# A change to a kernel

A Trainium2 kernel in raw Bass. Each change is traced through the code before it is run; then its result is given, and at the end why.

## The inputs

From the reference program:

~~~python
D_MODEL = 1024
BATCH = 1
SEQ = 512
DEPTH = 2
DEC_BATCH = 8
DEC_SEQ = 16
PAST_LEN = 256
CHUNK = 64
CONV_W = 4
EPS = 1e-6
SSD_HEADS = 16
SSD_HEAD_DIM = 64
SSD_INNER = SSD_HEADS * SSD_HEAD_DIM
SSD_GROUPS = 2
SSD_STATE = 64
SSD_CONV_DIM = SSD_INNER + 2 * SSD_GROUPS * SSD_STATE
LRU_WIDTH = 1024
LRU_BLOCKS = 16
LRU_BLOCK_DIM = LRU_WIDTH // LRU_BLOCKS
LRU_C = 8.0
PEER_HEADS = 8
PEER_KEYS = 128
PEER_EXPERTS = PEER_KEYS * PEER_KEYS
PEER_KEY_DIM = 256
PEER_TOPK = 16
PEER_BLOCK = 128
Z_END = SSD_INNER
XBC_END = Z_END + SSD_CONV_DIM
DT_END = XBC_END + SSD_HEADS
LX_END = DT_END + LRU_WIDTH
LY_END = LX_END + LRU_WIDTH
GS_END = LY_END + D_MODEL
IN_COLS = GS_END + D_MODEL
kernel_name = 'hybrid_ssd_rglru_peer_stream_step'
~~~

The reference program's inputs, by name, type and shape:

~~~text
x_prompt: float32 [1, 512, 1024]
x_sample: float32 [8, 16, 1024]
c_prompt: float32 [1, 1024]
c_sample: float32 [8, 1024]
state_ssd: float32 [2, 8, 16, 64, 64]
state_ssd_conv: float32 [2, 8, 3, 1280]
state_lru: float32 [2, 8, 1024]
state_lru_conv: float32 [2, 8, 3, 1024]
ln1_w: float32 [2, 1024]
ln2_w: float32 [2, 1024]
w_mod: float32 [2, 1024, 6144]
b_mod: float32 [2, 6144]
w_in: float32 [2, 1024, 6416]
ssd_conv_w: float32 [2, 4, 1280]
ssd_conv_b: float32 [2, 1280]
ssd_dt_bias: float32 [2, 16]
ssd_a_log: float32 [2, 16]
ssd_d: float32 [2, 16]
ssd_norm_w: float32 [2, 1024]
lru_conv_w: float32 [2, 4, 1024]
lru_conv_b: float32 [2, 1024]
lru_wa: float32 [2, 16, 64, 64]
lru_ba: float32 [2, 1024]
lru_wx: float32 [2, 16, 64, 64]
lru_bx: float32 [2, 1024]
lru_lambda: float32 [2, 1024]
w_br_ssd: float32 [2, 1024, 1024]
w_br_lru: float32 [2, 1024, 1024]
w_out: float32 [2, 1024, 1024]
peer_wq: float32 [2, 1024, 2048]
peer_k1: float32 [2, 128, 128]
peer_k2: float32 [2, 128, 128]
peer_u: float32 [2, 16384, 1024]
peer_v: float32 [2, 16384, 1024]
final_norm_w: float32 [1024]
~~~

## The kernel

This version passes the check below. Parts that the changes do not touch are left out, as marked.

~~~python
import concourse.bass as bass
from concourse import mybir
from contextlib import ExitStack
F32 = mybir.dt.float32
U32 = mybir.dt.uint32
ALU = mybir.AluOpType
ACT = mybir.ActivationFunctionType
AX = mybir.AxisListType
DEPTH, D, P = 2, 1024, 128
KT = D // P
H = P // 2
SEQ, STREAMS, SLEN = 512, 8, 16
TT = SEQ + STREAMS * SLEN
# ... lines 14 to 20 left out
PICKS = PH * TOPK
BLOCK = 32
BLOCKS = P // BLOCK
UNITS = PICKS
PAIRS = UNITS // 2
QUADS = UNITS // BLOCKS
# ... lines 27 to 29 left out
RING = 8
SLOTS = 4
TILES_E = DEPTH * NT
# ... lines 33 to 36 left out
REGIONS = 2 * DEPTH
# ... lines 38 to 55 left out
BASE = [bases(r % 2) for r in range(REGIONS)]
LENGTH = [BASE[r]["END"] for r in range(REGIONS)]
FINAL = 8
EARLY = 2
def norm_of(n):
    return n + (n >= 2 * EARLY)
def part(n, early):
    if n == 2 * EARLY:
        return (n, 0, 2 * P) if early else (n + 1, 2 * P, 3 * P)
    return norm_of(n), 0, NG[n // 2 % 2]
MOD_AT = {**{c: c for c in range(4)}, **{BASE[0]["X"] + c: 4 + c for c in range(8)}, **{BASE[0]["Z"] + c: 12 + c for c in range(12)}}
SHARE = {"N1": 4, "X": 14, "S": 11, "Z": 18, "LX": 17, "LRU": 24, "M": 17, "OUT": 18, "N2": 3, "Q": 24, "QE": 6}
def share(r, i):
# ... lines 69 to 77 stand in the diff
        return BLOCKS * s - 1, None, p
    e, block, quad, place = segment(s, 2 * p)
    i = 2 * p // length(s)
    past = BLOCKS * s + block - 1 if i > BLOCKS * (passes(s) - 1) or s and i == 0 else None
    after = (s, (block + 1) % BLOCKS) if i + 1 < BLOCKS * passes(s) else (s + 1, 0) if s + 1 < TILES_E else None
    return past, after, place // 2
def plan():
    out = []
    r, start = 0, BASE[0]["Q"] + 14
    fresh = [(0, p) for p in range(PAIRS)]
    for i in range(LENGTH[0]):
        if i >= start:
# ... lines 90 to 93 left out
    def window(pairs, steps, at, till):
        total, past, n = sum(share(*s) for s in steps), 0, 0
# ... lines 96 to 108 left out
    window(first[-14:], [(EARLY, i - BASE[EARLY]["X"]) for i in range(BASE[EARLY]["X"])], 1, 13)
    half = BASE[2]["Q"] + 14
# ... lines 111 to 131 left out
def loads_in(r, i):
    return sum(each for name, count, each in (("X", 10, 1), ("Z", 8, 1), ("LX", 8, 1), ("LRU", 8, 2), ("M", 32, 1), ("OUT", 8, 1), ("Q", 16, 1))
               if 0 <= i - BASE[r][name] < count)
PER = {"zeroed": 2, "sampled": 2, "modset": 3, "zscaled": 8, "xfill": 18, "conved": 18, "tapped": 18, "kept": 18, "xth": 10, "silued": 10, "acb": 2, "ea": 2, "seg": 4, "e": 4, "w": 2, "y": 2, "ys": 2,
       "state": 5, "front": 1, "cb0": 1, "sums": 1, "ydiag": 2, "mdta": 1, "btok": 1, "xdt": 1, "cbm": 1, "ex": 1, "xw": 1, "cw": 1, "stadd": 1,
       "yoff": 8, "sadd": 8, "sadded": 8, "bm": 1, "dtax": 1, "dec": 1, "dece": 1, "ysoff": 1, "stout": 1, "stcopy": 1,
# ... lines 138 to 146 left out
WRITTEN = DEPTH * 256
def same_group(s):
    return s % NT not in (2, 4)
def within(s):
    return sum(1 for u in range(s + 1) if same_group(u))
def choice_at(t):
    return PAIRS * (t - 1) + {1: 30, 4: -12, 6: 30, 9: 20}.get(t, 8)
def choice(s, p):
    for t in (s + 1, s + 2):
        if t < TILES_E and same_group(t - 1) and 0 <= PAIRS * s + p - choice_at(t) <= 28:
            return t, PAIRS * s + p - choice_at(t)
    return None, None
def passes(s):
    return 2 if s in (0, 5, 8) else 1
def length(s):
    return QUADS // passes(s)
def segment(s, u):
# ... lines 164 to 171 stand in the diff
    return sum(1 for u in range(DEPTH) for v in range(8) if (u, v) <= (l, j) and (8 + v) % 5 == (8 + j) % 5)
def chosen(r):
    return PH * sum(COUNT[u % 2] for u in range(r))
def build(nc, a):
    ctx = ExitStack()
    with ctx:
        def sb(name, shape, dt=F32):
            return ctx.enter_context(nc.sbuf_tensor(name, shape, dt))
        def sem(name):
            return ctx.enter_context(nc.semaphore(name))
        gathered = [sem(f"gathered_{n}") for n in range(RING)]
# ... lines 183 to 188 stand in the diff
        consts = sem("consts")
# ... lines 190 to 196 stand in the diff
        def at(name, n, i=0):
            return n * PER[name] + i + 1
        xT = sb("xT", [P, KT, TT])
        hT = sb("hT", [P, KT, TT])
        ring = sb("ring", [P, RING, 2 * D])
        wslot = sb("wslot", [P, SLOTS, D])
        hrow = sb("hrow", [P, 2, D])
        osb = sb("osb", [P, 2, 2 * P])
        blend8 = sb("blend8", [P, KT, BLOCK])
        diag = sb("diag", [P, RING, BLOCK])
        hid, gel, wgt = (sb(n, [P, 2 * RING]) for n in ("hid", "gel", "wgt"))
        picked = sb("picked", [P, 2, BLOCKS, 2, QUADS])
        units = sb("units", [P, 2, BLOCKS, 2, QUADS])
# ... lines 210 to 222 left out
        vec = sb("vec", [P, DEPTH, NV])
        cT = sb("cT", [P, KT, 32])
        modE = sb("modE", [P, DEPTH, 6 * KT, 9])
# ... lines 226 to 229 left out
        after = [sb(f"after{s}", [P, P]) for s in range(2)]
        stream_of = sb("stream_of", [P, STREAMS])
# ... lines 232 to 236 left out
        negA = sb("negA", [P, DEPTH, HEADS])
        lamH = sb("lamH", [P, DEPTH, KT])
        lam2 = sb("lam2", [P, DEPTH, KT])
# ... lines 240 to 266 left out
        def picks_of(s, j):
            return picked[:, s % 2, j % BLOCKS:j % BLOCKS + 2, 0, j // BLOCKS * TOPK:(j // BLOCKS + 1) * TOPK].bitcast(U32)
        def gate_of(s, j):
            return picked[:, s % 2, j % BLOCKS:j % BLOCKS + 2, 1, j // BLOCKS * TOPK:(j // BLOCKS + 1) * TOPK]
        def gates_of(s):
            return picked[:, s % 2, :, 1, :].rearrange("p r (h k) -> p r h k", h=2)
# ... lines 273 to 275 left out
        class Layout:
            def __init__(self, g):
                N = NG[g]
                self.N, self.PN, self.t0, self.nt, self.sample = N, PN[g], T0[g], COUNT[g], g == 1
                self.pad = HIST + self.PN + (STREAMS * (HIST + SLEN) if self.sample else 0)
# ... lines 281 to 289 left out
                self.bm = room(at, 2, STREAMS * NS)
# ... lines 291 to 297 left out
                if self.sample:
                    self.states = room(at + 5504, 5, 512)
# ... lines 300 to 309 left out
            def streams(self, v):
                return v[:, HIST + self.PN:self.pad].rearrange("p (b t) -> p b t", b=STREAMS)
        G = (Layout(0), Layout(1))
# ... lines 313 to 317 left out
        with nc.Block() as block:
            @block.sync
            def _(sp):
                n = 0
                def load(src, size=D):
                    nonlocal n
                    if n >= SLOTS:
                        sp.wait_ge(projected, n - SLOTS + 1)
                    sp.dma_start(wslot[:, n % SLOTS, 0:size], src).then_inc(wready[n % SLOTS], 16)
# ... lines 327 to 329 left out
                def mod_chunk(c):
                    if c >= 4:
                        sp.wait_ge(S["mod_main"], c - 3)
                    sp.dma_start(mod_slab[:, c % 4, :], a["w_modt"].rearrange("l c p k -> p (l c) k")[:, c, :]).then_inc(mod_in[c % 4], 16)
                sp.dma_start(xT[:], a["x_t"].rearrange("p (k t) -> p k t", k=KT)).then_inc(loaded["x"], 16)
                sp.dma_start(cin, a["c_t"].rearrange("p (k s) -> p k s", k=KT)).then_inc(loaded["c"], 16)
                sp.dma_start(vec[:], a["vectors"].rearrange("p (l c) -> p l c", l=DEPTH)).then_inc(loaded["vec"], 16)
                for c in range(4):
                    mod_chunk(c)
                def small_ones(l):
                    if l:
                        sp.wait_ge(S["dt_mm"], 2 * l)
                        sp.wait_ge(S["xfill"], at("xfill", 2 * l - 1, 17))
                        sp.wait_ge(S["scores"], at("scores", 2 * l - 1, 7))
                    sp.dma_start(wdt[:], a["w_dt"].rearrange("p (l c) -> p l c", l=DEPTH)[:, l, :]).then_inc(loaded["wdt"], 16)
                    sp.dma_start(histT[:], a["histories"].rearrange("p (l j c) -> p l j c", l=DEPTH, j=18)[:, l, :, :]).then_inc(loaded["hist"], 16)
                    sp.dma_start(kT[:], a["keys"].rearrange("p (l i k) -> p l i k", l=DEPTH, i=2)[:, l, :, :]).then_inc(loaded["keys"], 16)
                def states(l, loads):
                    lay = G[1]
                    for i in loads:
                        slot = i % 5
                        if i >= 5:
# ... lines 352 to 358 stand in the diff
                def weights():
                    for r in range(REGIONS):
                        l, g = divmod(r, 2)
                        if g == 0:
                            small_ones(l)
                        for j in range(10):
                            yield load(tile(l, TX + j))
                            if r == 0 and j == 3:
                                for c in range(4, 8):
                                    mod_chunk(c)
                            if r == 0 and 4 <= j < 8:
                                mod_chunk(4 + j)
# ... lines 371 to 373 left out
                        for j in range(8):
                            if g and j == 4:
                                states(l, range(13))
# ... lines 377 to 379 left out
                        for j in range(8):
# ... lines 381 to 383 left out
                            if g and j < 3:
                                states(l, (13 + j,))
# ... lines 386 to 388 left out
                        for j in range(8):
                            for first in (TGS, TBS, TGL, TBL):
                                yield load(tile(l, first + j))
                        for j in range(8):
                            yield load(tile(l, TOUT + j))
                        for j in range(16):
                            yield load(tile(l, TWQ + j))
                def spread(s, h):
                    sp.wait_ge(E["ready"], sum(passes(t) for t in range(s)) + h + 1)
                    if s >= 2:
                        sp.wait_ge(E["wgt"], (s - 1) * UNITS)
                    c = slice(h * length(s), (h + 1) * length(s))
# ... lines 401 to 407 stand in the diff
                        next(ahead)
                    t, place = choice(*e) if e else (None, None)
                    if place == 28:
                        spread(t, 0)
# ... lines 412 to 417 stand in the diff
                                spread(TILE0[r], passes(TILE0[r]) - 1)
                for _ in ahead:
                    pass
            @block.gpsimd
            def _(pool):
                n = 0
                def put(ins):
                    nonlocal n
                    ins.then_inc(consts, 1)
                    n += 1
                put(pool.memset(ident[:], 1.0))
                put(pool.memset(ones[:], 1.0))
# ... lines 430 to 439 left out
                                           pattern=[[-1, P]], channel_multiplier=1))
                put(pool.affine_select(out=stream_of[:], in_=stream_of[:], compare_op=ALU.is_ge, fill=0.0, base=0,
                                       pattern=[[-SLEN, STREAMS]], channel_multiplier=1))
                pool.wait_ge(consts, n)
                put(pool.affine_select(out=stream_of[:], in_=stream_of[:], compare_op=ALU.is_ge, fill=0.0,
                                       base=SLEN - 1, pattern=[[SLEN, STREAMS]], channel_multiplier=-1))
                put(pool.affine_select(out=upto[1][:], in_=upto[1][:], compare_op=ALU.is_ge, fill=0.0, base=0,
                                       pattern=[[-SLEN, STREAMS], [0, SLEN]], channel_multiplier=1))
                put(pool.affine_select(out=after[1][:], in_=after[1][:], compare_op=ALU.is_ge, fill=0.0,
                                       base=SLEN - 1, pattern=[[SLEN, STREAMS], [0, SLEN]], channel_multiplier=-1))
                pool.wait_ge(consts, n)
                assert n == CONSTS, n
# ... lines 452 to 464 stand in the diff
                                                bass.IndirectOffsetOnAxis(ap=units[:, s % 2, block, 0, quad:quad + 1].bitcast(U32), axis=0))\
                            .then_inc(gathered[n], 16)
            @block.tensor
            def _(pe):
                def ready(n):
                    pe.wait_ge(wready[n % SLOTS], 16 * (n // SLOTS + 1))
                def project(n, src, out):
                    ready(n)
                    for k in range(KT):
                        last = pe.matmul(out, wslot[:, n % SLOTS, k * P:(k + 1) * P], src(k), start=k == 0, stop=k == KT - 1)
                    last.then_inc(projected, 1)
                def normed(lay):
                    return lambda k: hT[:, k, lay.t0:lay.t0 + lay.N]
                def norm(n, i, squares, early=False):
                    lay = G[n // 2 % 2]
                    m, lo, hi = part(n, early)
                    for k in range(KT):
                        if i == squares[k] + 1:
# ... lines 483 to 486 left out
                            elif k == 0 and n % 2:
# ... lines 488 to 513 left out
                def x_stage(r, i):
                    l, g = divmod(r, 2)
                    lay = G[g]
# ... lines 517 to 533 left out
                    if 0 <= i < 10:
                        if i >= 2:
                            pe.wait_ge(S["xfill"], at("xfill", r, i - 2))
                        elif r:
                            pe.wait_ge(S["q_taken"], at("q_taken", r - 1, 14 + i))
                        project(POS[r, "X"] + i, normed(lay), bank(3 + i % 2)[:, 0:lay.N])
                def front(r, u):
                    l, g = divmod(r, 2)
                    lay, tt = G[g], l * NT + FIRST[g] + u
# ... lines 543 to 569 left out
                def ssd_tile(r, u, i):
                    l, g = divmod(r, 2)
                    lay, tt = G[g], l * NT + FIRST[g] + u
# ... lines 573 to 577 left out
                    if i == 1:
# ... lines 579 to 582 left out
                        elif u == 0:
# ... lines 584 to 587 left out
                        for hh in range(2):
                            for q in range(2):
                                last = pe.matmul(bank(5 + hh)[64 * q:64 * q + 64, :], ones[:, 0:64], heads4(2 * q + hh), start=True, stop=True)
# ... lines 591 to 625 left out
                def stream_parts(l, lay, tt, i):
                    if 5 <= i <= 7:
                        if i == 5:
                            pe.wait_ge(S["e"], at("e", tt, 3))
                        for b in ((0, 1), (2, 3, 4), (5, 6, 7))[i - 5]:
                            pe.wait_ge(state_in[b % 5], 16 * state_loads(l, b))
                            for j in range(8):
                                po = 64 * (j % 2)
                                for q in range(2):
                                    rows = slice(64 * q, 64 * q + 64)
                                    last = pe.matmul(bank(5 + q)[po:po + 64, j // 2 * P + b * SLEN:j // 2 * P + (b + 1) * SLEN],
                                                     lay.states[rows, b % 5, j * HD:(j + 1) * HD],
# ... lines 638 to 645 left out
                    if 9 <= i <= 16:
# ... lines 647 to 651 left out
                        else:
                            pe.wait_ge(S["sadded"], at("sadded", l, j - 2))
# ... lines 654 to 663 left out
                def z_stage(r, i):
                    l, g = divmod(r, 2)
                    lay = G[g]
                    if 0 <= i < 8:
                        if i >= 2:
                            pe.wait_ge(S["zg"], at("zg", r, i - 2))
                        elif lay.sample:
# ... lines 671 to 680 left out
                def lx_stage(r, i):
                    lay = G[r % 2]
# ... lines 683 to 688 left out
                def lru_stage(r, i):
                    l, g = divmod(r, 2)
                    lay = G[g]
                    if 0 <= i < 8:
# ... lines 693 to 698 left out
                        ready(n + 1)
# ... lines 700 to 702 left out
                        elif lay.sample:
                            pe.wait_ge(S["sadded"], at("sadded", l, 7))
# ... lines 705 to 713 left out
                def merge_stage(r, i):
                    l, g = divmod(r, 2)
                    lay = G[g]
                    if 0 <= i < 32:
# ... lines 718 to 720 left out
                        elif q == 1:
# ... lines 722 to 724 left out
                        elif q == 2:
# ... lines 726 to 743 left out
                def out_stage(r, i):
                    lay = G[r % 2]
                    if 0 <= i < 8:
# ... lines 747 to 749 left out
                        elif i == 1:
# ... lines 751 to 754 left out
                def q_stage(r, i):
                    l, g = divmod(r, 2)
                    lay = G[g]
# ... lines 758 to 774 left out
                    if 3 <= i < 19 and i % 2:
                        j = (i - 3) // 2
                        if j == 0:
                            pe.wait_ge(loaded["keys"], 16 * (l + 1))
                            pe.wait_ge(E["h_rows"], 2)
# ... lines 780 to 792 left out
                def final(t, i):
                    if i == 1:
# ... lines 795 to 801 left out
                        last.then_inc(F["sum"], 1)
# ... lines 803 to 811 left out
                def mix(r, i):
                    if r >= REGIONS:
                        return final(r - REGIONS, i)
                    b = BASE[r]
# ... lines 816 to 831 left out
                def values(pair):
                    s, p = divmod(pair, PAIRS)
                    for u in (2 * p, 2 * p + 1):
                        unit = s * UNITS + u
                        n = unit % RING
                        e, block, quad, place = segment(s, u)
                        if place == 0 and BLOCKS * s + block >= 2 and (quad or block < 2 or passes(s) == 1):
                            pe.wait_ge(E["osb"], BLOCKS * s + block - 1)
                        pe.wait_ge(E["diag"], unit + 1)
                        for c in range(BLOCKS):
                            last = pe.matmul(psum[c * BLOCK:(c + 1) * BLOCK, block % 2, block // 2 * 256:(block // 2 + 1) * 256], diag[:, n, :],
                                             ring[:, n, D + c * 256:D + (c + 1) * 256], start=quad == 0 and block < 2, stop=quad == QUADS - 1,
                                             skip_group_check=True)
                        last.then_inc(E["used"], 1)
                turned = {"o": 0, "h": 0}
                def turn_out(o):
                    pe.wait_ge(E["osb"], o + 1)
                    if o:
                        pe.wait_ge(E["o_read"], o)
                    pe.wait_ge(E["h_rows"], 2 + turned["h"])
                    for h in range(2):
                        last = pe.transpose(bank(2)[:, h * P:(h + 1) * P], osb[:, o % 2, h * P:(h + 1) * P], ident[:])
                    last.then_inc(E["o_turned"], 1)
                    turned["o"] += 1
                def rows_of(k, t, block, out):
                    v = hT[:, k, t * P + block * BLOCK:t * P + (block + 1) * BLOCK]
                    for c in range(BLOCKS):
                        last = pe.matmul(out[c * BLOCK:(c + 1) * BLOCK, :], v, ident[:], start=True, stop=True)
                    return last
                def turn_h(s, block, half):
# ... lines 862 to 864 left out
                    pe.wait_ge(E["h_rows"], 2 + turned["h"])
                    if t in FIRST and block == 0 and s and half == 0:
                        r = 2 * l + FIRST.index(t)
                        pe.wait_ge(S["modulated"], at("modulated", norm_of(2 * r + 1), 7))
                        if G[r % 2].sample:
                            pe.wait_ge(S["sampled"], at("sampled", l, 1))
                    for k in range(4):
                        last = rows_of(4 * half + k, t, block, bank(2)[:, k * P:(k + 1) * P])
                    last.then_inc(E["h_turned"], 1)
                    turned["h"] += 1
                def pair(s, p):
# ... lines 876 to 878 left out
                    past, after, place = around(s, p)
                    if past is not None and place == TURN_OUT[passes(s) == 1]:
                        turn_out(past)
                    for half in range(2):
                        if after and place == TURN_H[passes(s) == 1][half]:
# ... lines 884 to 892 left out
            @block.scalar
            def _(act):
                def norm(n, i, squares, mean, early=False):
                    r = n // 2
                    lay, l = G[r % 2], r // 2
                    m, lo, hi = part(n, early)
                    x = lambda k: xT[:, k, lay.t0 + lo:lay.t0 + hi]
                    for k in range(KT):
                        if i == squares[k]:
# ... lines 902 to 905 left out
                            elif k == 0 and r >= 2:
                                act.wait_ge(E["o_read"], BLOCKS * (FIRST[r % 2] + hi // P + NT * (l - 1)))
# ... lines 908 to 927 left out
                def fill(r, j, xpad, acc):
                    l, g = divmod(r, 2)
                    lay = G[g]
# ... lines 931 to 942 left out
                    act.activation(lay.streams(x)[:, :, 0:HIST], histT[:, j, :].rearrange("p (b t) -> p b t", b=STREAMS), ACT.Copy)
# ... lines 944 to 946 left out
                    act.activation(tails[:, j, HIST:27].rearrange("p (b t) -> p b t", b=STREAMS), lay.streams(x)[:, :, SLEN:], ACT.Copy)\
                       .then_inc(S["kept"], 1)
                def tap(r, j, x, acc):
                    lay = G[r % 2]
# ... lines 951 to 956 left out
                    elif j == 10 and lay.sample:
                        act.wait_ge(S["sadd"], at("sadd", l, 7))
                    elif 2 <= j < 10:
# ... lines 960 to 963 left out
                def x_stage(r, i):
                    lay = G[r % 2]
                    if 1 <= i < 11:
                        if i == 1 and not lay.sample:
                            act.wait_ge(S["zeroed"], at("zeroed", r // 2, 0))
                        elif i == 1:
# ... lines 970 to 986 left out
                def ssd_tile(r, u, i):
                    l, g = divmod(r, 2)
                    lay, tt = G[g], l * NT + FIRST[g] + u
# ... lines 990 to 997 left out
                    if i == 2:
                        for hh in range(2):
                            act.wait_ge(S["acb"], at("acb", tt, hh))
                            if hh == 0 and u:
                                act.wait_ge(S["y"], at("y", tt - 1, 1))
                            act.activation(lay.ea[:, 4 * hh:4 * hh + 4, :].rearrange("p h q -> p (h q)"), bank(5 + hh), ACT.Exp)\
# ... lines 1004 to 1009 left out
                    if s:
                        dst = a["new_ssd_sample"].rearrange("l b (i hh) p n -> (hh p) l i b n", hh=2)
                        if i == 8:
                            act.wait_ge(S["dec"], l + 1)
                            if l:
                                act.wait_ge(S["sadded"], at("sadded", l - 1, 7))
                            act.activation(dece[:], bank(7)[:, 0:64], ACT.Exp).then_inc(S["dece"], 1)
                        if i == 10:
                            act.wait_ge(S["stout"], l + 1)
                            act.activation(lay.stout, bank(7), ACT.Copy).then_inc(S["stcopy"], 1)
                            act.wait_ge(S["stcopy"], l + 1)
                            out = a["new_ssd_prompt"].rearrange("l o (q j hh) p n -> (hh p) (l o) q j n", q=2, hh=2)
                            v = lay.stout.rearrange("p (j q n) -> p q j n", j=4, q=2)
                            for q in range(2):
                                act.dma_start(out[:, l, q, :, :], v[:, q, :, :]).then_inc(written, 16)
# ... lines 1025 to 1032 stand in the diff
                def z_stage(r, i):
                    lay = G[r % 2]
                    if 1 <= i < 9:
                        j = i - 1
                        act.wait_ge(projected, POS[r, "Z"] + j + 1)
                        if j >= 2:
                            act.wait_ge(S["zg"], at("zg", r, j - 2))
                        act.activation(lay.zth[:, j % 2, :], bank(3 + j % 2)[:, 0:lay.N], ACT.Tanh, scale=0.5).then_inc(S["zth"], 1)
                    if 2 <= i < 10:
                        j = i - 2
                        act.wait_ge(S["zg"], at("zg", r, j))
                        if j >= 2:
# ... lines 1045 to 1049 left out
                def lx_stage(r, i):
                    lay = G[r % 2]
                    if 1 <= i < 9:
                        if i == 1 and lay.sample:
                            act.wait_ge(written, r // 2 * 256 + 32)
                        elif i == 1:
                            act.wait_ge(S["zeroed"], at("zeroed", r // 2, 1))
                        fill(r, 10 + i - 1, lay.lpad, lay.lacc)
                def lru_stage(r, i):
                    l, g = divmod(r, 2)
                    lay = G[g]
# ... lines 1061 to 1081 left out
                def merge_stage(r, i):
                    l, g = divmod(r, 2)
                    lay = G[g]
                    if 1 <= i < 33 and i % 2:
                        j, q = divmod(i - 1, 4)
                        q //= 2
                        act.wait_ge(projected, POS[r, "M"] + 4 * j + 2 * q + 1)
                        if r == 0 and i == 1:
                            act.wait_ge(S["mod_sum"], 24)
                        if j:
                            act.wait_ge(*((S["m2"], at("m2", r, j - 1)) if q else (S["m1"], at("m1", r, j - 1))))
                        act.activation(lay.gates[:, q, :], bank(3 + 2 * q)[:, 0:lay.N], ACT.Tanh, scale=0.5).then_inc(S["mg"], 1)
                    if lay.sample and 3 <= i < 17 and i % 2:
                        n = (i - 3) // 2
# ... lines 1096 to 1102 stand in the diff
                        if n < 5:
                            name, lo, hi = (("conv", 0, 4), ("conv", 4, 8), ("conv", 8, 10), ("lconv", 0, 4), ("lconv", 4, 8))[n]
                            new_p, new_s = a["new_ssd_conv_prompt" if name == "conv" else "new_lru_conv_prompt"], \
                                a["new_ssd_conv_sample" if name == "conv" else "new_lru_conv_sample"]
                            w = (hi - lo) * P
                            act.dma_start(new_p.rearrange("l b w c -> (l b w) c")[l * 3:l * 3 + 3, lo * P:hi * P], rows[0:3, 0:w]).then_inc(written, 16)
                            act.dma_start(new_s.rearrange("l b w c -> (l b w) c")[l * 24:l * 24 + 24, lo * P:hi * P], rows[3:27, 0:w]).then_inc(written, 16)
                        else:
                            c = slice((n - 5) * 512, (n - 4) * 512)
                            act.dma_start(a["new_lru_prompt"].rearrange("l b c -> (l b) c")[l:l + 1, c], rows[0:1, :]).then_inc(written, 16)
                            act.dma_start(a["new_lru_sample"].rearrange("l b c -> (l b) c")[l * 8:l * 8 + 8, c], rows[1:9, :]).then_inc(written, 16)
                def q_stage(r, i):
                    l, g = divmod(r, 2)
                    lay, s = G[g], l * NT + FIRST[g]
                    if i == 1 and r == 0:
                        act.wait_ge(S["qturn"], 1)
                        for half in range(2):
                            act.activation(hrow[:, 0, half * 512:(half + 1) * 512], bank(5 + half), ACT.Copy).then_inc(E["h_rows"], 1)
# ... lines 1121 to 1132 left out
                def final(t, i):
                    if i == 0:
                        act.wait_ge(E["o_read"], BLOCKS * (NT + t + 1))
                        if t:
                            act.wait_ge(F["sum"], t)
# ... lines 1138 to 1147 left out
                    if i == 7:
                        act.wait_ge(F["copied"], 2 * t + 2)
                        dst = a["y_prompt"].rearrange("o (t p) d -> p (o t) d", p=P)[:, t, :] if t < 4 else a["y_sample"].rearrange("b t d -> (b t) d")
                        act.dma_start(dst, fin_y).then_inc(written, 16)
                def mix(r, i):
                    if r >= REGIONS:
                        return final(r - REGIONS, i)
                    b = BASE[r]
# ... lines 1156 to 1168 left out
                def diagonals(s, p):
                    v = slice(2 * p % 16, 2 * p % 16 + 2)
                    _, block, quad, _ = segment(s, 2 * p)
                    last = s * UNITS + 2 * p + 2
                    act.wait_ge(E["dots"], last)
                    act.activation(gel[:, v], hid[:, v], ACT.Gelu_apprx_tanh).then_inc(E["gelu"], 1)
                    act.wait_ge(E["gelu"], last // 2)
                    for u in range(2):
                        c = (2 * p + u) % 16
                        act.activation(wgt[:, c:c + 1], gel[:, c:c + 1], ACT.Copy, scale=units[:, s % 2, block, 1, quad + u:quad + u + 1])\
                           .then_inc(E["wgt"], 1)
                    for pick in (last - 2, last - 1):
                        act.wait_ge(E["wgt"], pick + 1)
                        if pick >= RING:
                            act.wait_ge(E["used"], pick - RING + 1)
                        act.activation(diag[:, pick % RING, :], pick32[:], ACT.Copy, scale=wgt[:, pick % 16:pick % 16 + 1])\
                           .then_inc(E["diag"], 1)
                def take_out(o):
                    s, block = divmod(o, BLOCKS)
                    act.wait_ge(E["used"], s * UNITS + UNITS - (BLOCKS - 1 - block) * length(s))
                    if o >= 2:
                        act.wait_ge(E["o_turned"], o - 1)
                    act.activation(osb[:, o % 2, :], psum[:, block % 2, block // 2 * 256:(block // 2 + 1) * 256], ACT.Copy).then_inc(E["osb"], 1)
                copied = [0]
                def h_row(s, p, half):
                    e = segment(s, 2 * p)[0]
                    act.wait_ge(E["h_turned"], copied[0] + 1)
                    first = s * UNITS + 2 * p // length(s) * length(s)
                    if first:
                        act.wait_ge(E["dots"], first)
                    act.activation(hrow[:, (e + 1) % 2, half * 512:(half + 1) * 512], bank(2), ACT.Copy).then_inc(E["h_rows"], 1)
                    copied[0] += 1
                def pair(s, p):
                    if s < TILES_E:
                        diagonals(s, p)
                    past, after, place = around(s, p)
                    if past is not None and place == TAKE_OUT[passes(s) == 1]:
                        take_out(past)
                    for half in range(2):
                        if after and place == COPY_H[passes(s) == 1][half]:
                            h_row(s, p, half)
                    t, place = choice(s, p)
                    if place == 26:
# ... lines 1212 to 1218 left out
                act.wait_ge(loaded["c"], 16)
                act.wait_ge(consts, CONSTS)
                act.activation(cT[:, :, 0:9], cin, ACT.Silu).then_inc(U["c"], 1)
                act.wait_ge(loaded["x"], 16)
                act.wait_ge(U["c"], 1)
                act.wait_ge(U["vectors"], 1)
                for e, steps in PLAN:
                    for r, i in steps[:1]:
                        mix(r, i)
                    if e:
                        pair(*e)
                    for r, i in steps[1:]:
# ... lines 1231 to 1237 stand in the diff
                def st(ins):
                    nonlocal steps_done
                    ins.then_inc(stepped, 1)
                    steps_done += 1
                def settle():
                    dve.wait_ge(stepped, steps_done)
                def softplus_out(x, n, out):
                    ax, z, z2, q = (spw[:, i, 0:n] for i in range(4))
                    st(dve.tensor_scalar(z, ax, 2.0, None, ALU.add))
                    settle()
                    st(dve.reciprocal(z2, z))
                    settle()
# ... lines 1250 to 1265 left out
                def norm(n, i, mean, early=False):
                    r = n // 2
                    lay, l = G[r % 2], r // 2
# ... lines 1269 to 1303 left out
                def convolve(r, j, xpad, acc):
                    l, g = divmod(r, 2)
                    lay = G[g]
# ... lines 1307 to 1318 left out
                    elif lay.sample:
# ... lines 1320 to 1325 left out
                def x_stage(r, i):
                    l, g = divmod(r, 2)
                    lay = G[g]
# ... lines 1329 to 1356 left out
                def ssd_tile(r, u, i):
                    l, g = divmod(r, 2)
                    lay, tt = G[g], l * NT + FIRST[g] + u
# ... lines 1360 to 1410 left out
                    if s and i == 6:
# ... lines 1412 to 1414 left out
                        for q in range(2):
                            ins = dve.tensor_tensor(lay.bm[:, q, :].rearrange("p (b n) -> p b n", b=STREAMS),
                                                    lay.btok[:, q * NS:(q + 1) * NS].unsqueeze(1).to_broadcast([P, STREAMS, NS]),
# ... lines 1418 to 1425 left out
                    if s and 10 <= i <= 17:
                        j = i - 10
                        dve.wait_ge(S["dece"], l + 1)
                        v = lay.states[:, (8 + j) % 5, :].rearrange("p (b n) -> p b n", b=STREAMS)
# ... lines 1430 to 1433 left out
                        dve.tensor_tensor(v, v, bank(5 + j % 2).rearrange("p (b n) -> p b n", b=STREAMS), ALU.add).then_inc(S["sadded"], 1)
# ... lines 1435 to 1437 left out
                def z_stage(r, i):
                    l, g = divmod(r, 2)
                    lay = G[g]
# ... lines 1441 to 1461 left out
                def lx_stage(r, i):
                    lay = G[r % 2]
# ... lines 1464 to 1467 left out
                def lru_stage(r, i):
                    l, g = divmod(r, 2)
                    lay = G[g]
# ... lines 1471 to 1506 left out
                def merge_stage(r, i):
                    lay = G[r % 2]
# ... lines 1509 to 1524 left out
                def out_stage(r, i):
                    l, g = divmod(r, 2)
                    lay = G[g]
# ... lines 1528 to 1573 left out
                def look_up(q):
# ... lines 1575 to 1577 left out
                        st(dve.tensor_scalar(parts[:, 1, :], flat, TOPK - 1, None, ALU.bitwise_and))
                        settle()
                        st(dve.tensor_copy(partf[:], parts[:]))
                        settle()
                    eq = both[:].rearrange("p h (k a) -> p (h k) a", a=TOPK)
                    st(dve.tensor_tensor(eq, partf[:, q, :].unsqueeze(2).to_broadcast([P, 2 * TOPK, TOPK]),
                                         iota16[:].unsqueeze(1).to_broadcast([P, 2 * TOPK, TOPK]), ALU.is_equal))
                    settle()
                    eq = both[:].rearrange("p h (k a) -> p h k a", a=TOPK)
                    st(dve.tensor_tensor(eq, eq, keyf[:, q, :, :].unsqueeze(2).to_broadcast([P, 2, TOPK, TOPK]), ALU.mult))
                    settle()
                    st(dve.tensor_reduce(partf[:, q, :], both[:].rearrange("p h (k a) -> p (h k) a", a=TOPK), op=ALU.add, axis=AX.X))
# ... lines 1590 to 1596 stand in the diff
                                         float(s // NT * KEYS * KEYS), None, ALU.add))
                def gates(v, d):
                    st(dve.tensor_reduce(d, v, op=ALU.add, axis=AX.X))
                    settle()
                    st(dve.reciprocal(d, d))
                    settle()
                    st(dve.tensor_tensor(v, v, b16(d, TOPK), ALU.mult))
                    settle()
                def q_stage(r, i):
                    l, g = divmod(r, 2)
                    lay, s = G[g], l * NT + FIRST[g]
                    def score(j, u):
                        return bank(6)[:, 0:256] if u == 2 else bank(5 + 2 * (j % 2))[:, u * 256:(u + 1) * 256]
                    if 8 <= i < 21 and i % 4 == 0:
# ... lines 1611 to 1613 left out
                        if m == 3 or passes(s) == 2 and m == 1:
                            dve.sem_inc(E["ready"], 1)
# ... lines 1616 to 1630 left out
                def final(t, i):
                    if i == 2:
                        dve.wait_ge(F["sum"], t + 1)
# ... lines 1634 to 1643 left out
                def mix(r, i):
                    if r >= REGIONS:
                        return final(r - REGIONS, i)
                    b = BASE[r]
# ... lines 1648 to 1661 left out
                def dots(s, p):
                    for u in (2 * p, 2 * p + 1):
                        unit = s * UNITS + u
                        n = unit % RING
                        e, _, _, place = segment(s, u)
                        dve.wait_ge(gathered[n], 16 * (unit // RING + 1))
                        if place == 0:
                            dve.wait_ge(E["h_rows"], 2 * e + 2)
                        dve.scalar_tensor_tensor(out=ring[:, n, 0:D], in0=ring[:, n, 0:D], scalar=1.0, in1=hrow[:, e % 2, :],
                                                 op0=ALU.mult, op1=ALU.mult, accum_out=hid[:, u % 16:u % 16 + 1]).then_inc(E["dots"], 1)
                def residual(o):
                    s, block = divmod(o, BLOCKS)
# ... lines 1674 to 1677 left out
                    if t == 4 and block == 0:
                        dve.wait_ge(S["x_new"], at("x_new", 2 * l + 1, 7))
                    y = bank(2)[:, 0:2 * P].rearrange("p (h c t) -> p c h t", h=2, c=BLOCKS)
                    if t < 4:
                        m = modE[:, l, 5 * KT:6 * KT, 0:1].rearrange("p (c h) o -> p c h o", h=2).to_broadcast([P, BLOCKS, 2, BLOCK])
                        st(dve.tensor_tensor(blend8[:].rearrange("p (c h) t -> p c h t", h=2), y, m, ALU.mult))
                    else:
                        for b in range(2):
                            v = slice(b * SLEN, (b + 1) * SLEN)
                            m = modE[:, l, 5 * KT:6 * KT, 1 + 2 * block + b:2 + 2 * block + b].rearrange("p (c h) o -> p c h o", h=2)
                            st(dve.tensor_tensor(blend8[:, :, v].rearrange("p (c h) t -> p c h t", h=2), y[:, :, :, v],
                                                 m.to_broadcast([P, BLOCKS, 2, SLEN]), ALU.mult))
                    settle()
                    x = xT[:, :, t * P + block * BLOCK:t * P + (block + 1) * BLOCK]
                    dve.tensor_tensor(x, x, blend8[:], ALU.add).then_inc(E["o_read"], 1)
                def pair(s, p):
                    if s < TILES_E:
                        dots(s, p)
                    past, _, place = around(s, p)
                    if past is not None and place == ADD[passes(s) == 1]:
                        residual(past)
                    t, place = choice(s, p)
                    if t and place < 24:
                        m, piece = divmod(place, 6)
                        if piece < 2:
                            sum_up(t, 2 * m + piece)
                        elif piece < 4:
                            look_up(piece - 2)
                        elif piece == 4:
                            put(t, 2 * m)
                            st(dve.tensor_copy(gate_of(t, 2 * m), sums[:]))
                    if place == 25:
# ... lines 1710 to 1715 left out
                    if place == 27:
                        dve.wait_ge(E["exp_out"], within(t - 1))
                        gates(gates_of(t), den8)
                        dve.sem_inc(E["ready"], 1)
                dve.wait_ge(loaded["vec"], 16)
                v = spw[:, 0, 16:32]
                st(dve.tensor_scalar(v.rearrange("p (l k) -> p l k", l=DEPTH), vec[:, :, LAM:LAM + KT], -1.0, None, ALU.mult))
# ... lines 1723 to 1741 left out
_OUTS = [("y_prompt", (1, SEQ, D)), ("y_sample", (STREAMS, SLEN, D)),
         ("new_ssd_prompt", (DEPTH, 1, HEADS, HD, NS)), ("new_ssd_conv_prompt", (DEPTH, 1, HIST, CONVC)),
         ("new_lru_prompt", (DEPTH, 1, D)), ("new_lru_conv_prompt", (DEPTH, 1, HIST, D)),
         ("new_ssd_sample", (DEPTH, STREAMS, HEADS, HD, NS)), ("new_ssd_conv_sample", (DEPTH, STREAMS, HIST, CONVC)),
         ("new_lru_sample", (DEPTH, STREAMS, D)), ("new_lru_conv_sample", (DEPTH, STREAMS, HIST, D))]
def layout(x):
    import numpy as np
    def by_tiles(w, first, n):
        w = w[:, :, first:first + n * P].reshape(DEPTH, KT, P, n, P)
        return w.transpose(0, 3, 2, 1, 4).reshape(DEPTH, n, P, D)
    def columns(v, n):
        return v.reshape(DEPTH, n, P).transpose(2, 0, 1)
# ... lines 1754 to 1758 left out
    arrays["w_dt"] = w_in[:, :, DT0:DT0 + HEADS].reshape(DEPTH, KT, P, HEADS).transpose(2, 0, 1, 3).reshape(P, -1)
    arrays["w_modt"] = x["w_mod"].reshape(DEPTH, KT, P, 12, 512).transpose(0, 3, 2, 1, 4).reshape(DEPTH, 12, P, KT * 512)
    gate = np.zeros((DEPTH, KT, P, 2, P), np.float32)
    for i, name in enumerate(("lru_wa", "lru_wx")):
        for h in range(2):
            gate[:, :, h * 64:h * 64 + 64, i, h * 64:h * 64 + 64] = x[name].reshape(DEPTH, KT, 2, 64, 64)[:, :, h]
    arrays["w_gate"] = gate.reshape(DEPTH, KT, P, 2 * P)
# ... lines 1766 to 1770 left out
    arrays["vectors"] = np.concatenate(
        [columns(x["ssd_norm_w"], 8), columns(x["lru_ba"], 8), columns(x["lru_bx"], 8), columns(x["ssd_conv_b"], 10),
         columns(x["ssd_conv_w"], 40), columns(x["ln1_w"], 8), columns(x["ln2_w"], 8), columns(x["lru_lambda"], 8),
         columns(x["lru_conv_b"], 8), columns(x["lru_conv_w"], 32), columns(x["b_mod"], 48),
         np.broadcast_to(x["final_norm_w"].reshape(1, KT, P), (DEPTH, KT, P)).transpose(2, 0, 1),
         np.repeat(x["ssd_d"], HD, axis=1).reshape(DEPTH, KT, P).transpose(2, 0, 1), columns(x["state_lru"], 64),
         wide(x["ssd_a_log"]), wide(x["ssd_dt_bias"])], axis=2).reshape(P, DEPTH * NV)
    hist = np.concatenate([x["state_ssd_conv"], x["state_lru_conv"]], axis=3)
    arrays["histories"] = hist.reshape(DEPTH, 24, 18, P).transpose(3, 0, 2, 1).reshape(P, -1)
    state = x["state_ssd"].reshape(DEPTH, STREAMS, 2, 8, HD, NS)
    arrays["states_t"] = state.transpose(0, 1, 2, 5, 3, 4).reshape(DEPTH, STREAMS, P, 8 * HD)
    arrays["states_n"] = x["state_ssd"].reshape(DEPTH, STREAMS, 8, P, NS).transpose(0, 2, 3, 1, 4).reshape(DEPTH, 8, P, STREAMS * NS)
# ... lines 1783 to 1785 left out
def kernel(**inputs):
# ... lines 1787 to 1798 left out
    return tuple(r.results[0]["out_" + name] for name, _ in _OUTS)
~~~

## The check

Each version is built for the chip and then run in the instruction-level simulator with its race detector on. The run must end, and the outputs must be finite and agree with the reference within bounds. A version can fail by a data race, a semaphore race, a deadlock, NaN or inf, wrong values, a read of memory that it has not written, or a refusal by the build. The simulator fills memory that was never written with NaN and refuses most reads of bytes that still belong to an earlier tile. The race detector takes semaphore waits and drains, with what follows from them, as order. Queue order serves between TensorE's matmuls and transposes, except in the row-tile case below; on another engine it does not order a compute instruction's write after an earlier compute instruction's read, whatever the distance. It also counts as data races, when nothing orders them, two engines on one PSUM bank and 32-partition quadrant, reads included; two matmuls from different row tiles of one tiling mode into one bank and quadrant; and two Pool instructions in which different Q7 cores both read or both write the same 16 partitions, the cores being counted from each operand's start partition. A wait on an engine's compute instruction covers its earlier compute instructions. Most reads of SBUF or PSUM bytes last written under another tensor's name are refused, padding included.

## Change 1, to the kernel above

~~~diff
--- before.py
+++ after.py
@@ -69,9 +69,9 @@
     if r >= REGIONS:
         return 1
     if r == EARLY and i < BASE[r]["X"]:
-        return 2
+        return 4
     return SHARE[max((BASE[r][name], name) for name in SHARE if BASE[r][name] <= i)[1]]
-TAKE_OUT, TURN_OUT, ADD = (2, 3), (3, 5), (4, 6)
+TAKE_OUT, TURN_OUT, ADD = (1, 2), (2, 3), (3, 4)
 TURN_H, COPY_H = ((5, 6), (8, 11)), ((6, 7), (9, 12))
 def around(s, p):
     if s == TILES_E:
@@ -164,8 +164,10 @@
     i, place = divmod(u, length(s))
     h, block = divmod(i, BLOCKS)
     return BLOCKS * sum(passes(t) for t in range(s)) + i, block, h * length(s) + place, place
-def spreads(s):
-    return BLOCKS * BLOCKS * sum(passes(t) for t in range(s + 1))
+def spreads(s, h):
+    return sum(passes(t) for t in range(s)) + h
+def spread_count(s, h):
+    return 16 * BLOCKS * (spreads(s, h) // 2 + 1)
 def state_loads(l, i):
     return sum(1 for u in range(DEPTH) for v in range(16) if (u, v) <= (l, i) and v % 5 == i % 5)
 def state_stores(l, j):
@@ -183,6 +185,7 @@
         wready = [sem(f"weight_ready_{s}") for s in range(SLOTS)]
         mod_in = [sem(f"mod_in_{s}") for s in range(4)]
         state_in = [sem(f"state_in_{s}") for s in range(5)]
+        spread_in = [[sem(f"spread_in_{h}_{b}") for b in range(BLOCKS)] for h in range(2)]
         state_out = [sem(f"state_out_{s}") for s in range(5)]
         written = sem("written")
         loaded = {n: sem("loaded_" + n) for n in ("x", "vec", "c", "keys", "hist", "wdt")}
@@ -190,7 +193,7 @@
         U = {n: sem("setup_" + n) for n in ("c", "exp", "ax", "vectors")}
         projected = sem("projected")
         S = {n: sem(n) for n in PER}
-        E = {n: sem("peer_" + n) for n in ("ready", "spread", "dots", "gelu", "wgt", "diag", "used", "osb", "h_turned", "h_rows",
+        E = {n: sem("peer_" + n) for n in ("ready", "dots", "gelu", "wgt", "diag", "used", "osb", "h_turned", "h_rows",
                                            "o_turned", "o_read", "exp_in", "exp_out")}
         F = {n: sem("final_" + n) for n in ("sq", "sum", "mean", "root", "y", "turned", "copied")}
         stepped = sem("dve_step")
@@ -352,7 +355,7 @@
                             if i - 5 < 8:
                                 sp.wait_ge(S["yoff"], at("yoff", l, i - 5))
                             else:
-                                sp.wait_ge(state_out[slot], 16 * state_stores(l, i - 13))
+                                sp.wait_ge(state_out[slot], 32 * state_stores(l, i - 13))
                         name = "states_t" if i < 8 else "states_n"
                         sp.dma_start(lay.states[:, slot, :], a[name].rearrange("l i p c -> p (l i) c")[:, l * 8 + i % 8, :])\
                           .then_inc(state_in[slot], 16)
@@ -401,7 +404,12 @@
                     for block in range(BLOCKS):
                         for r in range(BLOCKS):
                             sp.dma_start(units[r * BLOCK:(r + 1) * BLOCK, s % 2, block, :, c],
-                                         picked[block * BLOCK:(block + 1) * BLOCK, s % 2, r, :, c]).then_inc(E["spread"], 16)
+                                         picked[block * BLOCK:(block + 1) * BLOCK, s % 2, r, :, c]).then_inc(spread_in[spreads(s, h) % 2][block], 16)
+                dst = a["new_ssd_sample"].rearrange("l b (i hh) p n -> (hh p) l i b n", hh=2)
+                def half_state(l, j):
+                    sp.wait_ge(S["sadded"], at("sadded", l, j))
+                    new = G[1].states[:, (8 + j) % 5, :].rearrange("p (b n) -> p b n", b=STREAMS)
+                    sp.dma_start(dst[:, l, j, 4:8, :], new[:, 4:8, :]).then_inc(state_out[(8 + j) % 5], 16)
                 ahead, taken = weights(), 0
                 for e, steps in PLAN:
                     while n < min(taken + SLOTS, REGIONS * LOADS):
@@ -412,6 +420,9 @@
                     for r, i in steps:
                         if r < REGIONS:
                             taken += loads_in(r, i)
+                            j = i - BASE[r]["S"] - 18
+                            if r % 2 and 0 <= j < 8:
+                                half_state(r // 2, j)
                             if passes(TILE0[r]) == 2 and i == BASE[r]["Q"] + 13:
                                 spread(TILE0[r], 0)
                             if i == BASE[r]["Q"] + 21:
@@ -452,13 +463,12 @@
                 table = a["peer_uv"].rearrange("l e d -> (l e) d")
                 for s in range(TILES_E):
                     for u in range(UNITS):
-                        if u == 0:
-                            pool.wait_ge(E["spread"], 16 * (spreads(s) - BLOCKS * BLOCKS * (passes(s) - 1)))
-                        elif passes(s) == 2 and u == UNITS // 2:
-                            pool.wait_ge(E["spread"], 16 * spreads(s))
                         unit = s * UNITS + u
                         n = unit % RING
-                        _, block, quad, _ = segment(s, u)
+                        _, block, quad, place = segment(s, u)
+                        if place == 0:
+                            h = quad // length(s)
+                            pool.wait_ge(spread_in[spreads(s, h) % 2][block], spread_count(s, h))
                         if unit >= RING:
                             pool.wait_ge(E["used"], unit - RING + 1)
                         pool.indirect_dma_start(ring[:, n, :], None, table,
@@ -1025,8 +1035,8 @@
                         if 11 <= i <= 18:
                             j = i - 11
                             act.wait_ge(S["sadded"], at("sadded", l, j))
-                            act.dma_start(dst[:, l, j, :, :], lay.states[:, (8 + j) % 5, :].rearrange("p (b n) -> p b n", b=STREAMS))\
-                               .then_inc(state_out[(8 + j) % 5], 16)
+                            new = lay.states[:, (8 + j) % 5, :].rearrange("p (b n) -> p b n", b=STREAMS)
+                            act.dma_start(dst[:, l, j, 0:4, :], new[:, 0:4, :]).then_inc(state_out[(8 + j) % 5], 16)
                 def ssd_stage(r, i):
                     for u in range(COUNT[r % 2]):
                         ssd_tile(r, u, i - 6 * u)
@@ -1096,7 +1106,7 @@
                         act.wait_ge(S["tail_t"], at("tail_t", l, n))
                         if n == 0:
                             for j in range(3, 8):
-                                act.wait_ge(state_out[(8 + j) % 5], 16 * state_stores(l, j))
+                                act.wait_ge(state_out[(8 + j) % 5], 32 * state_stores(l, j))
                         rows = lay.tail_rows[0:27, n, :] if n < 5 else lay.tail_rows[0:9, n, :]
                         act.activation(rows, bank(7)[0:27 if n < 5 else 9, :], ACT.Copy).then_inc(S["tail_c"], 1)
                         act.wait_ge(S["tail_c"], at("tail_c", l, n))
@@ -1231,7 +1241,7 @@
                         mix(r, i)
                 act.wait_ge(written, WRITTEN + 16 * NT)
                 for slot in range(5):
-                    act.wait_ge(state_out[slot], 16 * sum(1 for l in range(DEPTH) for j in range(8) if (8 + j) % 5 == slot))
+                    act.wait_ge(state_out[slot], 32 * sum(1 for l in range(DEPTH) for j in range(8) if (8 + j) % 5 == slot))
             @block.vector
             def _(dve):
                 steps_done = 0
@@ -1590,7 +1600,9 @@
                     settle()
                 def put(s, j):
                     if s >= 2 and j == 0:
-                        dve.wait_ge(E["spread"], 16 * spreads(s - 2))
+                        for h in range(passes(s - 2)):
+                            for block in range(BLOCKS):
+                                dve.wait_ge(spread_in[spreads(s - 2, h) % 2][block], spread_count(s - 2, h))
                     st(dve.scalar_tensor_tensor(partf[:, 0, :], partf[:, 0, :], float(KEYS), partf[:, 1, :], ALU.mult, ALU.add))
                     settle()
                     st(dve.tensor_scalar(picks_of(s, j), partf[:, 0, :].rearrange("p (h k) -> p h k", h=2),
~~~

### Trace

1. The hunks in order.
 - `share`: weight of the `EARLY` steps 2 to 4. `TAKE_OUT, TURN_OUT, ADD` become (1,2), (2,3), (3,4); these touch PSUM banks 0 to 2, `osb`, `xT`, and `E["used"]`, `E["osb"]`, `E["o_turned"]`, `E["o_read"]`.
 - `spreads(s, h)` now numbers spreads; `spread_count` is a target value.
 - `spread_in[2][BLOCKS]`: eight new semaphores; `E["spread"]` is removed.
 - `states` on SP waits 32 per store of a slot instead of 16.
 - `spread` increments `spread_in[...][block]`; `half_state` is new on SP, called at step S+18+j of odd regions.
 - The Pool waits per block at `place == 0`.
 - ACT stores streams 0:4 only; its two `state_out` waits double.
 - `put` waits on all blocks of tile s-2.

2. Spread numbering. `passes` is 2 for s in 0, 5, 8. The numbers are s0: 0,1; s1..s4: 2,3,4,5; s5: 6,7; s6: 8; s7: 9; s8: 10,11; s9: 12. Each block gets four DMAs (r = 0..3), so 64 per spread. `spread_count` gives 64*(k//2+1): 64 for k=0,1; 128 for k=2,3; 448 for k=12, the seventh even one. The counts agree.

3. Which units need which block? The gather reads `units[:, s % 2, block, 0, quad]`, all 128 partitions, from four DMAs on `units[r*BLOCK:(r+1)*BLOCK, s % 2, block, :, c]`. For s=0 the length is 16: u=0,16,32,48 have h=0, blocks 0..3; u=64 has quad 16 and `quad // length(s)` = 1. For s=1 the length is 32: u=0,32,64,96, h=0. The last trip, s=9 u=96, is block 3, spread 12, value 448. Every block is waited before its first gather. ACT's read `units[..., 1, ...]` follows `E["dots"]`, which follows `gathered`, which follows the Pool wait.

4. Can a later spread on the same semaphore help meet an earlier wait? The Trainium skill's DMA page warns that two DMAs in flight on one semaphore make intermediate counts meaningless, so spread k+2 must be issued only after spread k is complete.
 - k=2 (tile 1) against k=0: there is no `wgt` wait for s=1. But `E["ready"]` 3 comes at choice place 27, with `choice_at(1)` = 30, so DVE pair 57 of tile 0, after `gathered` of unit 114, which the Pool issued after all h=0 waits. Ordered.
 - k=3 against 1: `E["wgt"]` ≥ 128, all of tile 0. k=4 against 2, k=5 against 3, k=6 against 4, k=9 against 7, k=10 against 8: the same wait covers tile s-2.
 - k=8 (tile 6) against 6: ready at pair 57 of tile 5, beyond unit 64. Ordered.
 - k=12 (tile 9) against 10: `choice_at(9)` is pair 20 of tile 8, ready at pair 47, unit 94. Ordered.
 - k=7 (tile 5, h=1) against 5 (tile 4): `wgt` covers only tiles 0..3. `ready` comes from `q_stage` at i=20 of region 2, while pairs of tile 5 are planned from `half = BASE[2]["Q"] + 14`. If those precede step 20, tile 4's dots precede that increment. Lines 111 to 131 are left out, so this rests on the visible start. k=11 against 9 has the same form.

5. `put(s, 0)` waits for tile s-2. For s=2 it waits 64 on both parities, although spread 2 may already be raising parity 0. Step 4 shows spread 0 complete before spread 2 is issued, so only the first four DMAs meet 64. The old reads of `picked` by both passes are covered by the loop over h.

6. The state stores. ACT's half is `new[:, 0:4, :]`, SP's `new[:, 4:8, :]`; the destinations `dst[:, l, j, 0:4, :]` and `4:8` are disjoint. Both wait `S["sadded"]` at j. Per store 16+16 = 32 reaches `state_out[(8+j) % 5]`. Slot 3 serves j=0 and j=5; the reload i=13 waits 32 times the stores so far before j=5 exists, so counts do not mix. For j=3..7 ACT waits in the merge stage; the final wait is 32 times the stores. `dst` on SP is bound before use, the partition dimension is 128 and HWDGE does a plain copy.

7. Does SP wait on its own later work? `states(l, (13 + j,))` runs inside the `ahead` generator and waits for `state_out`, half of which SP now posts itself at step S+18+j. The `if g and j < 3` lies in the second eight-load loop after X, whose loads go out four ahead of `taken`. If that loop is LX and its load precedes the `if`, `states(13)` runs when LX load 1 is asked for, after step Z+5 is taken; `half_state(l, 0)` needs S+18 ≤ Z+5, hence Z ≥ S+13 for the odd regions. For j=1 and 2 both sides move by one, so it is one condition. If the wait were met before the store is issued, SP would hang for certain. The bases (lines 38 to 55) and most of lines 377 to 388 are left out, so this stays open.

8. Does `half_state` block SP harmfully? It waits for `sadded` j, which DVE produces at S+16+j (local 10+j, u=1). Loads for steps up to S+17+j, plus up to four ahead, were issued first. PE and DVE therefore have their weights to reach it.

9. The earlier drain. In a two-pass tile ACT at place 1 waits `E["used"]` for all of the previous segment; in `pair`, `diagonals` precedes it, so every diagonal of that segment is already issued. PE's `turn_out` at place 2 waits `E["osb"]`. If PE's `values` lag by at most three pairs, place 2 has done the pair at place -1, so no cycle arises inside the pairs; a lag of four would close one. PE's lag (lines 876 to 878) is left out. Single-pass places 2 and 3 leave one more pair of slack.

10. Bank safety of that drain. `take_out` reads bank `block % 2` after the segment's `used`; PE writes the other bank in the next segment and returns only after `E["osb"]` ≥ o-1. `turn_out` writes bank 2 after `E["o_read"]` ≥ o and after `h_rows` says earlier copies left bank 2. The residual at place 3 or 4 ends before `TURN_H` at 5 or 8 in program order. The waits, not the places, carry the order; `osb[o % 2]` is guarded by `o_turned` ≥ o-1.

11. The `EARLY` weight is uniform over those steps in the window made only of them, so it shifts pairs only in windows mixing them with others. ACT's norm still waits `o_read`. Semaphores grow by a net seven; the total cannot be formed from the printed lines.

12. Weighing. Every count agrees and the accesses followed have closing waits. The riskiest new access is SP's reload of a state slot behind its own half store, closed for data by `32 * state_stores(l, i - 13)`; its hazard is a hang, if Z starts too near S. Second is PE's lag against the earlier `TURN_OUT`. Neither shows as a fault in the printed lines, so the forecast is a pass, with deadlock as the main alternative.

Verdict before the run: it passes the check (chance of passing: 70 in 100).

### Result

The version passed the check.

## Why change 1 passed

A near version failed with a semaphore race:

~~~text
SemaphoreRace: SP (I-328) increments semaphore 123:spread_in_2 from 64 to 80 and is not ordered after Pool (I-1347)'s wait for it >= 64, which can be met by SP (I-305) (incremented it to 16), SP (I-306) (incremented it to 32), SP (I-307) (incremented it to 48), SP (I-308) (incremented it to 64) and also by SP (I-306) (incremented it to 32), SP (I-307) (incremented it to 48), SP (I-308) (incremented it to 64) and this update: on hardware the wait may pass after either.
~~~

From that version to this one:

~~~diff
--- before.py
+++ after.py
@@ -166,5 +166,7 @@
     return BLOCKS * sum(passes(t) for t in range(s)) + i, block, h * length(s) + place, place
 def spreads(s, h):
-    return BLOCKS * (sum(passes(t) for t in range(s)) + h + 1)
+    return sum(passes(t) for t in range(s)) + h
+def spread_count(s, h):
+    return 16 * BLOCKS * (spreads(s, h) // 2 + 1)
 def state_loads(l, i):
     return sum(1 for u in range(DEPTH) for v in range(16) if (u, v) <= (l, i) and v % 5 == i % 5)
@@ -184,5 +186,5 @@
         mod_in = [sem(f"mod_in_{s}") for s in range(4)]
         state_in = [sem(f"state_in_{s}") for s in range(5)]
-        spread_in = [sem(f"spread_in_{b}") for b in range(BLOCKS)]
+        spread_in = [[sem(f"spread_in_{h}_{b}") for b in range(BLOCKS)] for h in range(2)]
         state_out = [sem(f"state_out_{s}") for s in range(5)]
         written = sem("written")
@@ -403,5 +405,5 @@
                         for r in range(BLOCKS):
                             sp.dma_start(units[r * BLOCK:(r + 1) * BLOCK, s % 2, block, :, c],
-                                         picked[block * BLOCK:(block + 1) * BLOCK, s % 2, r, :, c]).then_inc(spread_in[block], 16)
+                                         picked[block * BLOCK:(block + 1) * BLOCK, s % 2, r, :, c]).then_inc(spread_in[spreads(s, h) % 2][block], 16)
                 dst = a["new_ssd_sample"].rearrange("l b (i hh) p n -> (hh p) l i b n", hh=2)
                 def half_state(l, j):
@@ -466,5 +468,6 @@
                         _, block, quad, place = segment(s, u)
                         if place == 0:
-                            pool.wait_ge(spread_in[block], 16 * spreads(s, quad // length(s)))
+                            h = quad // length(s)
+                            pool.wait_ge(spread_in[spreads(s, h) % 2][block], spread_count(s, h))
                         if unit >= RING:
                             pool.wait_ge(E["used"], unit - RING + 1)
@@ -1598,6 +1601,7 @@
                 def put(s, j):
                     if s >= 2 and j == 0:
-                        for block in range(BLOCKS):
-                            dve.wait_ge(spread_in[block], 16 * spreads(s - 2, passes(s - 2) - 1))
+                        for h in range(passes(s - 2)):
+                            for block in range(BLOCKS):
+                                dve.wait_ge(spread_in[spreads(s - 2, h) % 2][block], spread_count(s - 2, h))
                     st(dve.scalar_tensor_tensor(partf[:, 0, :], partf[:, 0, :], float(KEYS), partf[:, 1, :], ALU.mult, ALU.add))
                     settle()
~~~

The place that could most easily break is a count shared by successive spreads. Tile 0 has two passes, so `spread(0, 1)` may follow `spread(0, 0)` with nothing in the printed lines ordering it after every one of the Pool's first-pass waits (u = 0, 16, 32, 48): `E["ready"]` for it comes from `q_stage`, and the wgt wait applies only when `s >= 2`.

The near version gave each block one semaphore. Spread 0 raised it to 64 with SP (I-305) to (I-308). SP (I-328), whose step 64 to 80 fits the first DMA of spread 1 for block 2, could replace one of those four increments in the Pool's (I-1347) wait for 64. The rule behind the message: an increment that a wait does not count, but that could replace one it counts, must be ordered after that wait or after the increments that the wait counts, and this one is ordered after neither. The Trainium skill's DMA page gives the same hazard on hardware, two DMAs in flight sharing one semaphore.

`spread_in[spreads(s, h) % 2][block]` puts adjacent spreads on different semaphores, and `spread_count` gives 64 for spreads 0 and 1, 128 for 2 and 3, 448 for 12. Reuse comes two spreads later: spread 2 is issued after DVE's place 27, pair 57 of tile 0, behind `gathered` for unit 114, so behind all the Pool's first-pass waits. In the kernel before the change, `E["spread"]` was likewise one shared count; what ordered it is not pinned by the printed lines.

The trace in hindsight. The forecast was right. Step 4 decided it: it asked whether spread k+2 can help meet the wait for spread k, the hazard of the near version's message one spread closer. Its numbers recount: ready 3 for tile 1, pair 57, unit 114; pair 47, unit 94. Several closures rest on unseen lines: step 4 for spreads 7 and 11 (the plan), step 7 (the stage bases), step 9 (the PE's lag), and step 10, where the residual before `TURN_H` is placed by "program order" across two engines, lines 862 to 864 of `turn_h` being left out. The pass settles, for the simulator only, that spreads 7 and 11 do not race, the slot reload does not hang, and the earlier drain neither deadlocks nor conflicts in PSUM.

To carry over. When one semaphore counts several batches of DMAs, check for each wait that the next batch on that same semaphore is issued only after the wait has passed or after the batch it waits for has landed in full, as with the wait of `put` in step 5; if consecutive batches may overlap, give them different semaphores and check the order at each reuse.
